# A change to a kernel

A Trainium2 kernel in raw Bass. Each change is traced through the code before it is run; then its result is given, and at the end why.

## The inputs

From the reference program:

~~~python
D_MODEL = 1024
BATCH = 1
SEQ = 256
DEPTH = 1
EPS = 1e-6
HG_HEADS = 8
HG_KDIM = 128
HG_VDIM = 128
HG_CHUNK = 64
HG_WIDTH_K = HG_HEADS * HG_KDIM
HG_WIDTH_V = HG_HEADS * HG_VDIM
MLA_HEADS = 8
MLA_Q_RANK = 384
MLA_KV_RANK = 256
MLA_NOPE = 128
MLA_ROPE = 64
MLA_VDIM = 128
MLA_QK_DIM = MLA_NOPE + MLA_ROPE
ROPE_THETA = 10000.0
Q_BLOCK = 128
N_BRANCH = 2
IN_SPLITS = (HG_WIDTH_K, HG_WIDTH_K, HG_WIDTH_V, HG_WIDTH_V, MLA_Q_RANK, MLA_KV_RANK, MLA_ROPE, D_MODEL, D_MODEL)
IN_COLS = sum(IN_SPLITS)
N_GROUPS = 8
EXPERTS_PER_GROUP = 8
N_EXPERTS = N_GROUPS * EXPERTS_PER_GROUP
TOP_K_IN_GROUP = 2
EXPERT_FF = 512
MOE_BLOCK = 128
HEAD_DIM = 64
MOBA_HEADS = 8
MOBA_BLOCK = 256
MOBA_TOPK = 3
MOBA_Q_CHUNK = 8
DSA_HEADS = 8
DSA_TOPK = 256
DSA_Q_CHUNK = 16
IDX_HEADS = 8
IDX_DIM = 64
MEM_LEN = 256
X_HEADS = 4
X_HEAD_DIM = 128
RMS_EPS = 1e-6
N_BRANCH_2 = 3
MOBA_W = MOBA_HEADS * HEAD_DIM
DSA_W = DSA_HEADS * HEAD_DIM
X_W = X_HEADS * X_HEAD_DIM
NEG_INF = -jnp.inf
def setup_inputs(seed=0):
    out = dict(first_inputs(seed))
    for name, value in second_inputs(seed + 1).items():
        if name != "x":
            out[name + "_2"] = value
    return out
def setup_inputs(seed=0):
    import zlib
    import numpy as np
    out = dict(_drawn_inputs(seed))
    spreads = {}
    factors = {'hg_out_norm_w': 3.606,
     'mla_q_norm_w': 8.0,
     'mla_kv_norm_w': 6.854,
     'router_group_b': 3.869,
     'router_expert_b': 8.0,
     'g_in_2': 5.936,
     'b_merge_2': 8.0,
     'g_mem_2': 8.0}
    for name, (base, spread) in spreads.items():
        noise = np.random.default_rng([zlib.crc32(name.encode()), seed]).standard_normal(out[name].shape)
        drawn = base * np.exp(spread * noise) if base else spread * noise
        out[name] = __import__('jax').numpy.asarray(drawn.astype(out[name].dtype))
    for name, factor in factors.items():
        out[name] = (out[name] * factor).astype(out[name].dtype)
    return out
~~~

## The kernel

This version passes the check below. Parts that the changes do not touch are left out, as marked.

~~~python
from contextlib import ExitStack
import numpy as np
import concourse.bass as bass
from concourse import mybir
F32 = mybir.dt.float32
F32R = mybir.dt.float32r
I32 = mybir.dt.int32
U32 = mybir.dt.uint32
ALU = mybir.AluOpType
ACT = mybir.ActivationFunctionType
AX = mybir.AxisListType
P = 128
S = 256
NT = S // P
D = 1024
KC = D // P
# ... lines 17 to 21 left out
SLOT = 4096
# ... lines 23 to 32 left out
SEL = 128
TOPK = 64
LEVELS = [1, 2, 4, 8, 16, 32, 64]
C_ID, C_EPS, C_VEC, C_CAUS, C_TRI = 0, 128, 136, 336, 464
# ... lines 37 to 42 left out
V_ATT, V_FFN, V_IN2, V_MEM, V_HGN, V_LB0, V_LB1, V_LB, V_OML, V_QN, V_KVN, V_BM, V_FIN, V_MID = (
    0, 8, 16, 24, 32, 40, 48, 56, 64, 72, 75, 80, 104, 112)
def shape_constants():
# ... lines 46 to 52 left out
    for n, b in enumerate(LEVELS[:NSMALL - 1]):
        pair = (r // (2 * b) == q // (2 * b)) & (r % (2 * b) < b) & (q % (2 * b) >= b)
# ... lines 55 to 174 left out
    before = {"hv1": "cl", "cl": "hg0", "hg0": "hg1", "hg1": "ga0", "ga0": "ga1", "ga1": "gb0", "gb0": "gb1"}
# ... lines 176 to 307 left out
    for name, arg, _ in PLAN:
# ... lines 309 to 318 left out
def count_uses():
    n = dict.fromkeys(("P0", "P1", "A", "B"), 0)
    turn = 0
    for name, arg, regions in PLAN:
        use = {}
# ... lines 324 to 337 left out
NC_G = len(CHUNKS_G)
PAIRS = GROUPS // 2
def build(nc, ins, out):
    with ExitStack() as ctx:
        def sb(name, shape, dt=F32):
            return ctx.enter_context(nc.sbuf_tensor(name, shape, dt))
        def sem(name):
            return ctx.enter_context(nc.semaphore(name))
        ring = sb("ring", [P, SLOTS, SLOT])
        X = sb("X", [P, NT, D])
# ... lines 348 to 350 left out
        vec, rbias = consts[:, C_VEC:C_VEC + 128], consts[:, C_VEC + 128:C_CAUS]
        spare = sb("spare", [P, SLOT])
        early = sb("early", [P, 2048])
        rope1 = early[:, 1792:2048].rearrange("p (a n) -> p a n", a=4)
# ... lines 355 to 358 left out
        def area(a, *shape, off=0):
            n = int(np.prod(shape))
            ap = arena[:, a * 2048 + off:a * 2048 + off + n]
            if len(shape) == 1:
                return ap
            names = "abcd"[:len(shape)]
            kw = {names[i]: shape[i] for i in range(len(shape))}
            return ap.rearrange(f"p ({' '.join(names)}) -> p {' '.join(names)}", **kw)
# ... lines 367 to 372 left out
        for b in LEVELS[1:]:
            totals[b] = area(1, HH * S // b, off=HH * S - 2 * (HH * S // b))
# ... lines 375 to 377 left out
        cT = early[:, 0:1280].rearrange("p (a n) -> p a n", a=5)
        kpe2 = early[:, 1280:1536].rearrange("p (t n) -> p t n", t=NT)
        kpeT = early[:, 1536:1792]
        qn, kn, vm = area(0, HH, S), area(1, HH, S), area(3, NT, D)
        qpe, qpeT = area(5, NT, 512), area(5, 4, S, off=1024)
# ... lines 383 to 385 left out
        att_w, xw = area(8, 8, off=2040), area(9, KC, 2 * S)
        xT_raw = xw[:, :, 0:S]
        xjunk = area(0, NT, D)
        ones, root_diag, root_row = area(1, P), area(1, NT, P, off=P), area(1, S, off=3 * P)
# ... lines 390 to 392 left out
        xs = [area(10, KC, SEL, off=1024 * i) for i in range(2)]
        gs, hid, hidT = area(11, FF), area(11, FF, off=512), area(11, 4, P, off=1024)
        selTs = area(11, S, off=1536)
        ysb = area(13, D)
        fifth = area(13, 2, 1024)
        x_squares = area(13, 4, 512)
        selA = area(12, NT, EG, CAP, off=1088)
        selW = area(12, NT, EG, CAP, off=1344)
        L = area(12, NT, 72)
        lrow = area(12, NT, 8, off=256)
        PAD = NEXP + EG
        masked, marked = area(12, NT, NEXP, off=1600), area(12, NT, NEXP, off=1728)
# ... lines 405 to 411 stand in the diff
        xT_mid, junk, junk2 = area(10, KC, S), area(12, NT, D), area(2, NT, D)
        mid_ones, mid_diag, mid_row = area(11, P), area(11, NT, P, off=P), area(11, S, off=3 * P)
        qkT = {"iq": area(2, 4, S), "dq": area(2, 4, S, off=1024), "dk": area(3, 4, S),
               "mq": area(3, 4, S, off=1024), "mk": area(4, 4, S)}
        ikT = area(4, S, off=1024)
        ikr = area(4, NT, P, off=1280)
        iw = area(4, NT, 8, off=1536)
        dv, mv = area(5, NT, 512), area(5, NT, 512, off=1024)
        soft_2, prT_2 = area(6, 2, 1024), area(7, 2, 8, P)
        xqT, xkT = area(8, 4, S), area(13, 4, S, off=1024)
        xva, xvb = (a.rearrange("p (t n) -> p t n", t=NT) for a in (rt_sb[:, 0:512], spare[:, 0:512]))
        ropeA, ropeB = area(9, NT, 512, off=1024), area(13, NT, 512)
        relu_s = area(8, 2, 512, off=1024)
        sg = {"mg": area(10, 4, S), "dg": area(10, 4, S, off=1024), "xg": area(11, 4, S)}
# ... lines 426 to 431 left out
        h_sums["y"] = [area(13, 4, P, off=1536), area(10, 4, P), area(13, 4, P, off=1024), area(10, 4, P, off=512)]
# ... lines 433 to 435 left out
        w_5, w_7, w_8 = ([area(a, 4, 256, off=1024 * i) for i in range(2)] for a in (5, 7, 8))
        first_sums = {n: (w_spare, w_5)[i % 2] for i, n in enumerate(FIRST[:-6])}
        first_sums |= {"wa0": w_7, "wa1": w_8, "wb0": w_7, "wb1": w_8}
        first_sums |= {"wo0": [area(11, 4, 256, off=1024), area(13, 4, 256)],
                       "wo1": [area(10, 4, 256, off=1024), area(11, 4, 256, off=1024)]}
        w_sums = [[x.rearrange("p (k n) -> p k n", k=4) for x in t] for t in
                  ((spare[:, 2560:3584], area(9, 1024), area(11, 1024, off=1024)),
# ... lines 443 to 446 left out
        kept_1, kept_2 = (score[:, 0:256], dmask[:, 0:256]), (early[:, 0:256], early[:, 256:512])
        wa_out = area(5, 4, S)
        wrow, wrow_f = consts[:, C_LEV:C_LEV + D], area(8, D, off=1024)
        ps = {"P0": ctx.enter_context(nc.psum_tensor("psP0", [P, 1024], F32)),
              "P1": ctx.enter_context(nc.psum_tensor("psP1", [P, 1024], F32)),
              "A": ctx.enter_context(nc.psum_tensor("psA", [P, 1024], F32)),
              "B": ctx.enter_context(nc.psum_tensor("psB", [P, 1024], F32))}
# ... lines 454 to 468 left out
        squares, roots = sem("squares"), sem("roots")
# ... lines 470 to 478 left out
        relus = sem("relus")
        rt_max, rt_exp, rt_mask = sem("rt_max"), sem("rt_exp"), sem("rt_mask")
        rt_max2, rt_exp2 = sem("rt_max2"), sem("rt_exp2")
        rounds_ready = sem("rounds_ready")
        chunk_in = [sem(f"chunk_in_{i}") for i in range(4)]
        part_in = sem("part_in")
# ... lines 485 to 490 stand in the diff
        counted = sem("counted")
        xh_made, xh_copied = sem("xh_made"), sem("xh_copied")
        sel_ready, pos_step = sem("sel_ready"), sem("pos_step")
        selW_ready, selT_full, selT_copied = sem("selW_ready"), sem("selT_full"), sem("selT_copied")
        gathered, xs_ready = sem("gathered"), sem("xs_ready")
# ... lines 496 to 512 left out
        def wait_full(e, key, region=None):
            for r, n in USE[key].items():
                if region in (None, r):
                    e.wait_ge(full[r], n)
        def wait_empty(e, key, region=None):
# ... lines 518 to 524 left out
        def may_fill(e, key, region=None):
# ... lines 526 to 528 left out
        def bc(ap, shape, axis):
            return ap.unsqueeze(axis).broadcast_to(shape)
# ... lines 531 to 534 left out
        def unit_ap(name):
            slot, _, _, (_, _, _, cols, kc) = unit_at[name]
            return ring[:, slot, 0:kc * cols].rearrange("p (k n) -> p k n", k=kc)
# ... lines 538 to 574 left out
        def chunk_of(c):
            return held[c % 4], chunk_in[c % 4]
        SCATTER = [(0, 0, 0), (0, 1, 512), (1, 0, 0), (1, 1, 512)]
        def moe_tensor(pe):
            zG, zU = ps["P0"][:, 0:512], ps["P0"][:, 512:1024]
            zY, zA, zH, zS = ps["P1"], ps["A"], ps["B"][:, 0:512], ps["B"][:, 512:768]
            def gather(first=0, to=KC):
                for k in range(first, to):
                    for t in range(NT):
                        mm = pe.matmul(zA[:, k * P:(k + 1) * P], xnf[:, t, k * P:(k + 1) * P],
# ... lines 585 to 592 stand in the diff
                else:
# ... lines 594 to 607 stand in the diff
                for _ in range(n):
                    pe.matmul(ps["B"][:, 768:896], one, one, start=True, stop=True)
            def weights(pair, c, f, j):
                if isinstance(pair, int) and pair == 0 and c == 4 and f == 0 and j < 2:
                    return fifth[:, j]
                return held[c % 4][:, f, j]
            def down(pair, c, half, last=False):
                by_columns = held[c % 4][:, 1].rearrange("p e n -> p (e n)").rearrange("p (h e n) -> p h e n", h=2, e=EG)
                if not last:
                    if isinstance(pair, int) and pair == 0 and c == 4:
                        pe.wait_ge(refill_in, 32)
                    wait_chunk(pair, c)
                elif half == 0:
                    ones_product(4)
                    wait_chunk(pair, c, True)
                for f in range(2):
# ... lines 624 to 628 left out
                    for cols in range(2):
                        if halves and last and cols == 0:
                            pe.wait_ge(third_in, 16)
                        if halves and last and cols == 1:
                            ones_product(3)
                            wait_chunk(pair, c, True)
                        for j in range(EG):
                            mm = pe.matmul(zY[j * CAP:(j + 1) * CAP, cols * 512:(cols + 1) * 512],
                                           hidT[:, 2 * half + f, j * CAP:(j + 1) * CAP],
                                           by_columns[:, cols, j] if halves else
                                           weights(pair, c, f, j)[:, cols * 512:(cols + 1) * 512],
                                           start=(half == 0 and f == 0), stop=(half == 1 and f == 1))
                        if half == 1 and f == 1 and cols == 0:
                            mm.then_inc(y_half, 1)
                mm.then_inc(used, 1)
            def scatter(parts, none=False):
                rows = xnf[:, 0, :] if none else ysb
                for n in parts:
                    t, half, c = SCATTER[n]
                    pe.matmul(zA[:, c:c + 512], selTs[:, t * P:(t + 1) * P],
                              rows[:, half * 512:(half + 1) * 512], start=True, stop=True).then_inc(scattered, 1)
# ... lines 650 to 656 stand in the diff
            def memory_keys(o):
                pe.wait_ge(xk_copied, o) if o else pe.wait_ge(xk_in, 16)
                for k in range(KC):
                    mm = pe.matmul(ps["B"][:, 768:1024], wxk[:, k, o * P:(o + 1) * P], memT[:, k, :],
                                   start=(k == 0), stop=(k == KC - 1))
                mm.then_inc(xk_made, 1)
            def memory_values(t):
                pe.wait_ge(xv_copied, t) if t else pe.wait_ge(xvb_in, 16)
                for k in range(KC):
                    mm = pe.matmul(ps["B"][:, 768:1024], memT[:, k, t * P:(t + 1) * P], wxvb[:, k],
# ... lines 667 to 675 stand in the diff
                for u in range(2):
                    last = end and u == 1
# ... lines 678 to 684 stand in the diff
                    pe.wait_ge(y_copied, it * 2 + 1)
                    pe.wait_ge(selT_copied, it + 1)
                    scatter((0, 1), peeled and it == 0)
                    up(pair, c + 1, zG, xs[u], 1, end)
                    if keys:
                        memory_keys(2 * it - 2)
# ... lines 691 to 693 left out
                    up(pair, c + 2, zU, xs[u], 0, end)
                    if peeled and it == 0:
                        second_head()
                    pe.wait_ge(added, it * 4 + 2)
                    scatter((2, 3), peeled and it == 0)
                    up(pair, c + 3, zU, xs[u], 1, end)
# ... lines 700 to 705 left out
                    gather()
                    if peeled and it == 0:
# ... lines 708 to 721 left out
                    down(pair, c + 4, 0, last)
                    down(pair, c + 5, 1, last)
            wait_empty(pe, ("root_row", "mem"))
            wait_empty(pe, ("rank", 0))
            wait_empty(pe, ("proj", "xva"))
# ... lines 727 to 732 left out
            pe.wait_ge(xs_ready, last * 2 + 2)
# ... lines 734 to 754 left out
        def moe_scalar(act):
# ... lines 756 to 764 left out
            def one_group(it, keys=False, values=False, first=False):
# ... lines 766 to 772 left out
                if first:
                    act.wait_ge(xh_made, 1)
                    act.activation(xva[:, :, P:2 * P], ps["B"][:, 768:1024].rearrange("p (t n) -> p t n", t=NT),
# ... lines 776 to 796 left out
        def route(dve, link, tt):
            iota8 = consts[:, C_IOTA8:C_IOTA8 + 8]
            rev8 = consts[:, C_REV8:C_REV8 + 8]
            other = area(12, NT, 8, off=320)
            place = area(12, NT, 8, off=384)
            rev2 = bc(rev8, [P, NT, 8], 1)
# ... lines 803 to 810 left out
            link(tt(other, rev2, bc(first, [P, NT, 8], 2), ALU.not_equal))
            link(dve.scalar_tensor_tensor(out=masked.rearrange("p t (g e) -> p t g e", g=8), in0=bc(other, [P, NT, 8, 8], 3),
# ... lines 813 to 837 left out
        def weigh(dve, link, tt):
            one0 = area(12, NT, NEXP, off=1856)
# ... lines 840 to 851 left out
                link(dve.scalar_tensor_tensor(out=W[:, t, 0:NEXP], in0=marked[:, t, :], scalar=small[:, 218 + t:219 + t],
                                              in1=one0[:, t, :], op0=ALU.mult, op1=ALU.add))
            link(dve.tensor_copy(W[:, :, NEXP:PAD], W[:, :, 0:EG]))
            link(dve.tensor_scalar(pos[:, :, NEXP:PAD], pos[:, :, 0:EG], -float(CAP), None, ALU.add))
        def select(dve, tt, columns):
            iota = consts[:, C_IOTA:C_IOTA + CAP].unsqueeze(1).unsqueeze(1).broadcast_to([P, NT, EG, CAP])
# ... lines 858 to 878 stand in the diff
                    for u in range(2):
                        it = dve.snap((r * PAIRS + q) * 2 + u)
                        first = q * (2 * EG) + u * EG
                        add(it, 0, 1)
                        dve.wait_ge(sel_ready, it + 1)
                        w4 = W[:, :, bass.ds(first, EG)].unsqueeze(3).broadcast_to([P, NT, EG, CAP])
# ... lines 885 to 892 left out
                        rows(it + 1, xs[1 - u])
# ... lines 894 to 897 left out
            def add_last(n):
                t, half, _ = SCATTER[n]
                dve.wait_ge(scattered, last * 4 + (n + 1))
                dst = X[:, t, half * 512:(half + 1) * 512]
                tt(dst, dst, ps["AB"[t]][:, half * 512:half * 512 + 512], ALU.add).then_inc(added, 1)
            def rows_copy(t):
                r = "AB"[t]
                wait_full(dve, ("norm", "mid"), r)
                tt(xT_mid[:, 4:KC, t * P:(t + 1) * P], ps[r][:, 512:1024].rearrange("p (k n) -> p k n", k=4),
                   bc(vec[:, V_MID + 4:V_MID + KC], [P, 4, P], 2), ALU.mult).then_inc(empty[r], 1)
# ... lines 908 to 918 left out
        def _(sp):
            for n in range(4):
                lo, hi = (0 if n == 0 else 8 + 1024 * n), 8 + 1024 * (n + 1)
                sp.dma_start(first_sb[:, lo:hi], ins[f"first{n}"]).then_inc(xT_in[n], 16)
            sp.dma_start(ring[:, 0, 0:SLOT // 2], ins["u_hf0"]).then_inc(landed[0], 16)
            sp.dma_start(consts[:, 0:C_CAUS], ins["consts"][:, 0:C_CAUS]).then_inc(consts_in, 16)
            for t in range(NT):
                sp.dma_start(X[:, t, :], ins["x"][0][t * P:(t + 1) * P, :]).then_inc(x_in[t], 16)
            def load(units, n):
                name, tensor, c0, cols, kc = units[n]
# ... lines 929 to 935 left out
                dst = ring[:, slot, 0:kc * cols].rearrange("p (k n) -> p k n", k=kc)
                src = ins[f"u_{name}"].rearrange("p (k n) -> p k n", k=kc)
                sp.dma_start(dst, src).then_inc(land, 16)
            for n in range(1, len(UNITS_1)):
                if n == 2:
                    sp.dma_start(consts[:, C_CAUS:NLOADED], ins["consts"][:, C_CAUS:]).then_inc(masks_in, 16)
                if UNITS_1[n][0] == "wb0":
                    wait_full(sp, ("cnorm", 0))
                    sp.wait_ge(roped, 1)
                    sp.dma_start(mem[:, :, :], ins["mem_2"][0].rearrange("(t p) d -> p t d", p=P)).then_inc(mem_in, 16)
                if UNITS_1[n][0] == "wo1":
                    wait_full(sp, ("scores", 2))
                    sp.dma_start(memT.rearrange("p k s -> p (k s)"), ins["memT"]).then_inc(memT_in, 16)
                    sp.dma_start(wxvb, ins["u_xvb"].rearrange("p (k n) -> p k n", k=KC)).then_inc(xvb_in, 16)
                    sp.dma_start(wrow, ins["final_norm_w"].unsqueeze(0).broadcast_to([P, D])).then_inc(row_in, 16)
                load(UNITS_1, n)
                if UNITS_1[n][0] == "wa1":
                    sp.wait_ge(spread, 1)
                    sp.dma_start(rtw[:, :, 0:8], ins["router_group_w"][0].rearrange("(k p) n -> p k n", p=P)).then_inc(rt_in, 16)
                    sp.dma_start(rtw[:, :, 8:72], ins["router_expert_w"][0].rearrange("(k p) n -> p k n", p=P)).then_inc(rt_in, 16)
                    wait_full(sp, ("proj", "gb1"))
                    sp.dma_start(wxk, ins["u_xk"].rearrange("p (k n) -> p k n", k=KC)).then_inc(xk_in, 16)
            def before_chunk(c):
# ... lines 959 to 969 stand in the diff
                    if c == 4:
                        sp.wait_ge(half_used, 1)
                        sp.dma_start(dst[:, SLOT // 2:SLOT], src[:, SLOT // 2:SLOT]).then_inc(refill_in, 16)
# ... lines 973 to 988 stand in the diff
                    sp.wait_ge(used, r * (GROUPS * NC_G) + q * (2 * NC_G) + (c - 2))
                    sp.dma_start(both[c // 2 % 2], source(q * NC_G + c // 2)).then_inc(chunk_in[c % 4], 16)
            def last_pair(r):
                q = PAIRS - 1
                pair_loads(r, q, 8)
                for c in range(8, 2 * NC_G):
                    src, dst = source(q * NC_G + c // 2)[:, c % 2 * 2 * SLOT:(c % 2 + 1) * 2 * SLOT], chunk(c)
                    sp.wait_ge(used, r * (GROUPS * NC_G) + q * (2 * NC_G) + (c - 3))
                    if c < 2 * NC_G - 1:
                        sp.dma_start(dst, src).then_inc(chunk_in[c % 4], 16)
                    else:
                        at = SLOT + SLOT // 2
                        sp.dma_start(dst[:, 0:SLOT], src[:, 0:SLOT]).then_inc(part_in, 16)
                        sp.dma_start(dst[:, SLOT:at], src[:, SLOT:at]).then_inc(third_in, 16)
                        sp.dma_start(dst[:, at:], src[:, at:]).then_inc(chunk_in[c % 4], 16)
# ... lines 1004 to 1014 left out
            for n in range(len(UNITS_2)):
                if n < SLOTS_2:
                    sp.wait_ge(used, rounds * (GROUPS * NC_G) - (1 if n < 2 else 0))
                if UNITS_2[n][0] == "um":
                    sp.wait_ge(index_added, 6)
                    sp.dma_start(wrow_f, ins["g_final_2"].unsqueeze(0).broadcast_to([P, D])).then_inc(row_in, 16)
# ... lines 1021 to 1027 left out
        def _(pool):
# ... lines 1029 to 1031 left out
            wait_full(pool, ("proj", "xva"))
            pool.memset(selTs, 0.0).then_inc(no_rows, 1)
        @block.tensor
        def _(pe):
            def transposes(key, src_of, region, n, done=True):
# ... lines 1037 to 1055 left out
            def rows_out(cols):
                return lambda z: [z[:, t * 512:t * 512 + cols] for t in range(NT)]
            def feats_out(z):
                return [z[:, c * S:(c + 1) * S] for c in range(4)]
            def feature_major(key, name, src, kc=8, c0=0, stride=P):
                w = unit_ap(STEP_UNIT.get(name, name))
                proj(key, name, lambda o, k: w[:, k, c0 + o * stride:c0 + o * stride + P],
                     lambda o, k: src[:, k, :], kc, feats_out)
            def token_major(key, name, src, kc=8, w=None, cols=512):
                w = unit_ap(name) if w is None else w
                proj(key, name, lambda o, k: src[:, k, o * P:(o + 1) * P],
                     lambda o, k: w[:, k], kc, rows_out(cols))
# ... lines 1068 to 1143 left out
            for name, arg, _ in PLAN:
# ... lines 1145 to 1160 left out
                elif name == "proj" and arg == "wo1":
                    wait_unit(pe, arg)
                    def first_columns():
                        wait_empty(pe, ("proj", "wo0"))
# ... lines 1165 to 1168 left out
                    may_fill(pe, ("xT", 1), "A")
                    for i in range(4, KC):
                        tr = pe.transpose(ps["A"][:, i * P:(i + 1) * P], X[:, 0, i * P:(i + 1) * P], ident)
                    tr.then_inc(full["A"], 1)
                elif name == "proj" and arg == "rt":
# ... lines 1174 to 1183 left out
                    wait_empty(pe, ("proj", "wo1"))
# ... lines 1185 to 1193 left out
                elif name == "proj":
                    unit = STEP_UNIT.get(arg, arg)
                    if arg == "xva":
                        pe.wait_ge(xva_in, 16)
# ... lines 1198 to 1201 left out
                    if arg == "wo0":
                        seven_out(key, arg, "y", ("proj", "wb0"), ("proj", "wb1"))
                        continue
                    if arg == "w20":
                        seven_out(key, arg, "z", ("proj", "ux0"), ("proj", "ux1"))
                        continue
                    if arg in FAST:
# ... lines 1209 to 1215 left out
                        continue
                    if arg == "hf0":
                        r = region_of(key)
                        dsts, w = feats_out(ps[r]), ring[:, 0, 0:SLOT // 2].rearrange("p (k n) -> p k n", k=KC)
# ... lines 1220 to 1239 left out
                    elif arg in ("hv0", "hv1", "hg0", "hg1", "cl"):
                        token_major(key, arg, hT)
                    elif arg == "ch":
                        token_major(key, arg, hT, cols=192)
# ... lines 1244 to 1247 left out
                    elif arg in ("uq0p", "uq1p"):
                        w = ring[:, unit_at[unit][0], 0:3 * 768].rearrange("p (k h c) -> p k h c", k=3, h=4)[:, :, :, P:192]
                        token_major(key, arg, cT, kc=3, w=w, cols=256)
                    elif arg in ("kn0", "kn1"):
                        feature_major(key, arg, cT[:, 3:5, :], kc=2, c0=512 * int(arg[2]))
                    elif arg in ("vm0", "vm1"):
                        i = int(arg[2])
                        token_major(key, arg, cT[:, 3:5, :], kc=2, w=unit_ap(unit)[:, :, 512 * i:512 * i + 512])
# ... lines 1256 to 1259 left out
                    elif arg in ("wb0", "wb1"):
# ... lines 1261 to 1263 left out
                    elif arg in ("iq", "dq", "dk", "dv", "mq", "mk", "mv"):
                        if arg == "iq" and upto:
                            pe.wait_ge(raw_copied, upto // 8 + upto // 12)
                            wait_empty(pe, ("norm", "mid"), "A" if upto == 8 else "B")
                        if arg == "dq":
                            wait_empty(pe, ("root_row", "mid"))
                        token_major(key, arg, xT_mid if arg == "iq" else hT)
                    elif arg == "ikw":
                        token_major(key, arg, xT_mid, cols=72)
                    elif arg in ("xq", "mg", "dg", "xg") or arg[:2] == "gl":
# ... lines 1274 to 1280 stand in the diff
                        if arg[2] == "0":
                            wait_empty(pe, ("pv", last))
                        feature_major(key, arg, sg[kind], kc=4, c0=512 * int(arg[2]))
                    elif arg == "w21":
                        wait_empty(pe, ("proj", "ux1"))
                        if upto is None:
                            w = unit_ap(arg)
                            wait_empty(pe, ("scores", 10))
                            for c, z in ((0, ps["A"][:, 0:256]), (256, ps[region_of(key)][:, 512:768])):
# ... lines 1290 to 1293 left out
                        else:
                            token_major(key, arg, gl[0])
                elif name == "level":
# ... lines 1297 to 1312 left out
                    else:
                        may_fill(pe, key)
                        for h in range(HH):
                            mm = pe.matmul(ps["A"][:, h * P:(h + 1) * P], k[:, h, 0:P], q[:, h, P:S],
                                           start=True, stop=True)
                        mm.then_inc(full["A"], 1)
# ... lines 1319 to 1322 left out
                elif name == "hg_out":
# ... lines 1324 to 1328 left out
                    for t, r in enumerate("AB"):
                        may_fill(pe, key, r)
                        for h in range(HH):
                            dst = ps[r][:, h * P:(h + 1) * P]
                            if t:
                                pe.matmul(dst, hattn[:, 2, h, :], hv[:, 0, h * P:(h + 1) * P], start=True, stop=False)
                            mm = pe.matmul(dst, hattn[:, t, h, :], hv[:, t, h * P:(h + 1) * P], start=(t == 0), stop=True)
# ... lines 1336 to 1369 left out
                elif name == "scores":
# ... lines 1371 to 1384 left out
                    for n, (i, hl) in enumerate(pairs):
# ... lines 1386 to 1390 left out
                        dst = ps["A"][:, i * nk:(i + 1) * nk]
# ... lines 1392 to 1400 left out
                    mm.then_inc(full["A"], 1)
# ... lines 1402 to 1405 left out
                elif name == "pv":
# ... lines 1407 to 1415 left out
                    if arg == 9:
                        wait_empty(pe, ("proj", "xva"))
# ... lines 1418 to 1425 left out
                    for i, hl, b in order:
                        h = h0 + hl
                        if kind in ("mla", "cross"):
                            v = vm[:, b, h * P:(h + 1) * P] if kind == "mla" else (xva, xvb)[h // 2][:, b, h % 2 * P:(h % 2 + 1) * P]
                            dst = ps["B"][:, hl * P:(hl + 1) * P]
                        else:
                            v = (dv if kind == "dsa" else mv)[:, b, h * 64:(h + 1) * 64]
                            dst = ps["B"][64 * (h % 2):64 * (h % 2) + 64, (hl // 2) * P:(hl // 2 + 1) * P]
# ... lines 1434 to 1448 left out
        def _(act):
# ... lines 1450 to 1454 left out
            act.dma_start(ints[:, 0:2], ins["places"][:, :]).then_inc(pos_in, 16)
# ... lines 1456 to 1462 left out
            def evac_copy(key, dst, region=None, view=None, func=ACT.Copy, **kw):
                r = region or region_of(key)
                act.wait_ge(full[r], USE[key][r])
                act.activation(dst, view(ps[r]), func, **kw).then_inc(empty[r], 1)
            four = lambda z: z[:, :].rearrange("p (c n) -> p c n", c=4)
            rows = lambda z: z[:, :].rearrange("p (t n) -> p t n", t=2)
            for name, arg, _ in PLAN:
                key = (name, arg)
                if name == "norm" and arg != "mid":
                    if arg == "x":
# ... lines 1473 to 1481 left out
                        act.activation(vec[:, V_LB:V_LB + 8], vec[:, V_LB:V_LB + 8], ACT.Sigmoid).then_inc(lb_sig, 1)
# ... lines 1483 to 1486 left out
                elif name == "xT":
                    if arg == 0:
                        act.activation(small[:, 236:237], eps, ACT.Sqrt)
                        wait_empty(act, ("proj", "wo0"))
# ... lines 1491 to 1500 left out
                    else:
                        wait_empty(act, ("proj", "wo1"))
                        act.activation(x_squares[:, 3], X[:, 1, 512:D], ACT.Square,
                                       accum_out=small[:, 231:232]).then_inc(squares, 1)
# ... lines 1505 to 1703 left out
        def _(dve):
# ... lines 1705 to 1709 left out
            def tt(o, a, b, op):
                return dve.tensor_tensor(o, a, b, op)
# ... lines 1712 to 1717 left out
            rows = lambda z: z[:, :].rearrange("p (t n) -> p t n", t=2)
            def into_T(key, dst, wcol):
                for t, r in enumerate("AB"):
                    dve.wait_ge(full[r], USE[key][r])
                    tt(dst[:, :, t * P:(t + 1) * P], ps[r][:, :].rearrange("p (k n) -> p k n", k=KC),
                       bc(vec[:, wcol:wcol + KC], [P, KC, P], 2), ALU.mult).then_inc(empty[r], 1)
# ... lines 1724 to 1842 left out
            for name, arg, _ in PLAN:
                key = (name, arg)
                if name == "norm" and arg == "x":
# ... lines 1846 to 1856 left out
                    tt(vec[:, V_LB:V_LB + 8], vec[:, V_LB0:V_LB0 + 8], vec[:, V_LB1:V_LB1 + 8], ALU.subtract).then_inc(lb_diff, 1)
                    tt(vec[:, V_MID:V_MID + 8], vec[:, V_IN2:V_IN2 + 8], vec[:, V_FIN:V_FIN + 8], ALU.mult)
                elif name == "root_row":
# ... lines 1860 to 1863 left out
                    if arg == "mem":
                        dve.wait_ge(mem_weighed, 1)
                        tt(memT, memT, bc(row, [P, KC, S], 1), ALU.mult).then_inc(empty[r], 1)
# ... lines 1867 to 1873 left out
                    if arg == "x":
                        half = KC // 2
                        tt(hT[:, 0:half, :], raw[:, 0:half, :], bc(row, [P, half, S], 1), ALU.mult).then_inc(hT_half, 1)
                        tt(hT[:, half:KC, :], raw[:, half:KC, :], bc(row, [P, half, S], 1), ALU.mult).then_inc(empty[r], 1)
                    else:
                        tt(hT[:, :, :], raw[:, :, :], bc(row, [P, KC, S], 1), ALU.mult).then_inc(empty[r], 1)
# ... lines 1880 to 1883 left out
                elif name == "halves" and arg in ("y", "z"):
                    s1, s2, _, s4 = h_sums[arg]
                    n, h = 4 * HALVES.index(arg), Y if arg == "y" else gl[0]
                    wait_empty(dve, ("proj", "wb1" if arg == "y" else "ux1"))
# ... lines 1888 to 1912 left out
                elif name == "proj" and arg == "hf0":
                    wait_full(dve, key)
                    r = region_of(key)
                    tt(pre[:, 0:4, :], four(ps[r]), bc(root_row, [P, 4, S], 1), ALU.mult).then_inc(empty[r], 1)
# ... lines 1917 to 1945 left out
                elif name == "mnorm":
                    dve.wait_ge(memT_in, 16)
                    dve.memset(mid_ones, 1.0)
                    tt(memT, memT, bc(vec[:, V_MEM:V_MEM + KC], [P, KC, S], 2), ALU.mult).then_inc(mem_weighed, 1)
# ... lines 1950 to 2089 left out
                elif name == "cnorm":
# ... lines 2091 to 2095 left out
                    for t, r in enumerate("AB"):
                        dve.wait_ge(full[r], USE[key][r])
                        tt(cT[:, :, t * P:(t + 1) * P], ps[r][:, 0:640].rearrange("p (k n) -> p k n", k=5),
                           bc(vec[:, V_QN:V_QN + 5], [P, 5, P], 2), ALU.mult).then_inc(empty[r], 1)
                elif name == "hg_out":
# ... lines 2101 to 2108 left out
                    for t, r in enumerate("AB"):
                        o3 = hgo[:, t, :].rearrange("p (h n) -> p h n", h=HH)
                        tt(o3, ps[r][:, :].rearrange("p (h n) -> p h n", h=HH),
                           bc(small[:, 144 + 8 * t:152 + 8 * t], [P, HH, P], 2), ALU.mult).then_inc(empty[r], 1)
# ... lines 2113 to 2115 left out
                elif name == "hg_outT":
                    for t, r in enumerate("AB"):
                        dve.wait_ge(full[r], USE[key][r])
                        dve.tensor_scalar(oaT[:, :, t * P:(t + 1) * P], ps[r][:, :].rearrange("p (k n) -> p k n", k=KC),
                                          vec[:, V_HGN:V_HGN + 1], None, ALU.mult).then_inc(empty[r], 1)
                elif name == "index":
                    t, h0, nh = (0, 4 * arg, 4) if arg < 2 else (1, 2 * (arg - 2), 2)
                    nk = P * (t + 1)
                    dst = score[:, 0:P] if t == 0 else score[:, P:384]
                    wait_empty(dve, key)
                    for i in range(nh):
                        bank, at = index_at(i, nk)
                        src = relu_s[:, arg % 2, 256 * bank + at:256 * bank + at + nk]
# ... lines 2129 to 2150 left out
                elif name == "soft":
# ... lines 2152 to 2174 left out
                    x.then_inc(empty["A"], 1)
                    dve.wait_ge(empty["A"], USE["scores", g]["A"])
                    link(dve.tensor_reduce(rsum, s3, AX.X, ALU.max))
                    dve.tensor_scalar(nmax, rsum, -1.0, None, ALU.mult).then_inc(sm_max, 1)
                elif name == "normal":
# ... lines 2180 to 2186 left out
                    tt(s3, s3, bc(rsum, [P, nh, nk], 2), ALU.mult).then_inc(probs, 1)
# ... lines 2188 to 2206 left out
                elif name == "xT":
                    if arg == 0:
                        dve.wait_ge(rt_in, 32)
                        tt(rtw, rtw, bc(vec[:, V_FFN:V_FFN + KC], [P, KC, 72], 2), ALU.mult).then_inc(rt_scaled, 1)
                    elif arg == 2:
                        wait_full(dve, key)
                        dve.tensor_copy(hT[:, 4:KC, P:S], ps["B"][:, 512:1024].rearrange("p (k n) -> p k n", k=4)).then_inc(empty["B"], 1)
                        dve.wait_ge(squares, 1)
# ... lines 2215 to 2240 left out
def laid_out(inputs):
    given = {name: np.ascontiguousarray(inputs[name]) for name in _AS_THEY_ARE}
    for name, tensor, c0, cols, kc in UNITS_1 + UNITS_2 + UNITS_MEM:
# ... lines 2244 to 2279 left out
    for c, (which, half) in enumerate(CHUNKS_G):
        w = np.asarray(inputs[f"expert_{which}"])[0]
        rows = 2 if which == "w2" else 4
# ... lines 2283 to 2289 left out
def kernel(**inputs):
# ... lines 2291 to 2293 left out
    arrays, ins = {}, {}
    for name, a in laid_out(inputs).items():
        arrays[f"in_{name}"] = a
        ins[name] = nc.dram_tensor(f"in_{name}", a.shape, mybir.dt.from_np(a.dtype), kind="ExternalInput").ap()
# ... lines 2298 to 2301 left out
~~~

## The check

Each version is built for the chip and then run in the instruction-level simulator with its race detector on. The run must end, and the outputs must be finite and agree with the reference within bounds. A version can fail by a data race, a semaphore race, a deadlock, NaN or inf, wrong values, a read of memory that it has not written, or a refusal by the build. The simulator fills memory that was never written with NaN and refuses most reads of bytes that still belong to an earlier tile.

## Change 1, to the kernel above

~~~diff
--- before.py
+++ after.py
@@ -405,7 +405,7 @@
         top8, pairs = (small[:, o:o + 16].rearrange("p (t n) -> p t n", t=NT) for o in (160, 176))
         M, W, pos = area(12, NT, NEXP, off=512), area(12, NT, PAD, off=640), area(12, NT, PAD, off=776)
         memT = area(1, KC, S)
-        wxva, wxvb = area(10, 2, KC, P), early[:, :].rearrange("p (k n) -> p k n", k=KC)
+        wxva, wxvh, wxvb = area(10, KC, P), area(10, KC, P, off=1024), early[:, :].rearrange("p (k n) -> p k n", k=KC)
         wxk = spare[:, :].rearrange("p (k n) -> p k n", k=KC)
         mem = area(13, NT, D)
         xm, xo = area(0, NT, D), area(5, NT, D)
@@ -485,6 +485,7 @@
         third_in, half_used, refill_in = sem("third_in"), sem("half_used"), sem("refill_in")
         used, y_half = sem("used"), sem("y_half")
         raw_half, raw_copied = sem("raw_half"), sem("raw_copied")
+        xvh_in, slot_in, gathered_first, xs_first = (sem(n) for n in ("xvh_in", "slot_in", "gathered_first", "xs_first"))
         xva_in, xvb_in, xv_made, xv_copied = sem("xva_in"), sem("xvb_in"), sem("xv_made"), sem("xv_copied")
         rt_in, xk_in, xk_made, xk_copied = sem("rt_in"), sem("xk_in"), sem("xk_made"), sem("xk_copied")
         rt_scaled, ffn_sums, tokens_ready = sem("rt_scaled"), sem("ffn_sums"), sem("tokens_ready")
@@ -585,8 +586,12 @@
                                        selA[:, t].rearrange("p j c -> p (j c)"), start=(t == 0), stop=(t == NT - 1))
                     if k % 4 == 3:
                         mm.then_inc(gathered, 1)
+                    elif to == 2:
+                        mm.then_inc(gathered_first, 1)
             def wait_chunk(pair, c, end=False):
                 if c % 2 and (isinstance(pair, int) and pair == 0):
+                    if c == 3:
+                        pe.wait_ge(slot_in, 16)
                     pe.wait_ge(chunk_in[c % 4], 16 * (c // 4 + 1))
                 elif c % 2 and end and c >= 8:
                     pe.wait_ge(chunk_in[c % 4], 64)
@@ -594,14 +599,17 @@
                     pe.wait_ge(chunk_in[(c - c % 2) % 4], pair * 48 + 16 * (c // 4 + 1))
             def up(pair, c, z, x, half, end=False):
                 wait_chunk(pair, c, end)
+                initial = isinstance(pair, int) and pair == 0 and c == 0
                 for k in range(4):
+                    if initial and k == 2:
+                        pe.wait_ge(xs_ready, 1)
                     for j in range(EG):
                         mm = pe.matmul(z[j * CAP:(j + 1) * CAP, :], x[:, 4 * half + k, j * CAP:(j + 1) * CAP],
                                        held[c % 4][:, k // 2, j, (k % 2) * 512:(k % 2 + 1) * 512],
                                        start=(half == 0 and k == 0), stop=(half == 1 and k == 3))
-                    if isinstance(pair, int) and pair == 0 and c == 0 and k == 1:
+                    if initial and k == 1:
                         mm.then_inc(half_used, 1)
-                        gather(6, KC)
+                        gather(4, KC)
                 mm.then_inc(used, 1)
             def ones_product(n):
                 one = consts[:, C_ONE:C_ONE + P]
@@ -650,7 +658,8 @@
             wait_empty(pe, ("proj", "rt"))
             pe.wait_ge(tokens_ready, 1)
             pe.wait_ge(sel_ready, 1)
-            gather(0, 6)
+            gather(0, 2)
+            gather(2, 4)
             pe.wait_ge(rounds_ready, 1)
             rounds = pe.value_load(ints[0:1, 2:3], min_val=0, max_val=S // CAP - 1) + 1
             pe.wait_ge(no_rows, 1)
@@ -667,9 +676,10 @@
                                    start=(k == 0), stop=(k == KC - 1))
                 mm.then_inc(xv_made, 1)
             def second_head():
+                pe.wait_ge(xvh_in, 16)
                 for t in range(NT):
                     for k in range(KC):
-                        mm = pe.matmul(ps["B"][:, 768 + t * P:768 + (t + 1) * P], memT[:, k, t * P:(t + 1) * P], wxva[:, 1, k],
+                        mm = pe.matmul(ps["B"][:, 768 + t * P:768 + (t + 1) * P], memT[:, k, t * P:(t + 1) * P], wxvh[:, k],
                                        start=(k == 0), stop=(k == KC - 1))
                 mm.then_inc(xh_made, 1)
             def two_groups(pair, peeled=False, end=False):
@@ -678,7 +688,10 @@
                     it = 2 * pair + u if peeled else pe.snap(pair * 2 + u)
                     keys, values = peeled and it in (1, 2), peeled and it == 3
                     c = NC_G * u
-                    pe.wait_ge(xs_ready, it * 2 + 1)
+                    if peeled and it == 0:
+                        pe.wait_ge(xs_first, 1)
+                    else:
+                        pe.wait_ge(xs_ready, it * 2 + 1)
                     pe.wait_ge(gate_read, it + 1)
                     up(pair, c, zG, xs[u], 0, end)
                     pe.wait_ge(xs_ready, it * 2 + 2)
@@ -858,21 +871,25 @@
             p4 = pos[:, :, columns].unsqueeze(3).broadcast_to([P, NT, EG, CAP])
             tt(selA, iota, p4, ALU.is_equal).then_inc(sel_ready, 1)
         def experts(dve, link, tt):
+            dve.wait_ge(gathered_first, 1)
+            tt(xs[0][:, 0:2, :], ps["A"][:, 0:256].rearrange("p (k n) -> p k n", k=2),
+               bc(vec[:, V_FFN:V_FFN + 2], [P, 2, SEL], 2), ALU.mult).then_inc(xs_first, 1)
             dve.wait_ge(rounds_ready, 1)
             rounds = dve.value_load(ints[0:1, 2:3], min_val=0, max_val=S // CAP - 1) + 1
             one_up(dve, "dve")
-            def rows(it, x):
+            def rows(it, x, done=0):
                 for h in range(2):
+                    k0, k1 = max(4 * h, done), 4 * h + 4
                     dve.wait_ge(gathered, it * 2 + (h + 1))
-                    tt(x[:, 4 * h:4 * h + 4, :], ps["A"][:, 512 * h:512 * h + 512].rearrange("p (k n) -> p k n", k=4),
-                       bc(vec[:, V_FFN + 4 * h:V_FFN + 4 * h + 4], [P, 4, SEL], 2), ALU.mult).then_inc(xs_ready, 1)
+                    tt(x[:, k0:k1, :], ps["A"][:, P * k0:P * k1].rearrange("p (k n) -> p k n", k=k1 - k0),
+                       bc(vec[:, V_FFN + k0:V_FFN + k1], [P, k1 - k0, SEL], 2), ALU.mult).then_inc(xs_ready, 1)
             def add(it, *parts):
                 for n in parts:
                     t, half, c = SCATTER[n]
                     dve.wait_ge(scattered, it * 4 + (n + 1))
                     dst = X[:, t, half * 512:(half + 1) * 512]
                     tt(dst, dst, ps["A"][:, c:c + 512], ALU.add).then_inc(added, 1)
-            rows(0, xs[0])
+            rows(0, xs[0], done=2)
             weigh(dve, link, tt)
             with dve.Fori(0, rounds) as r:
                 with dve.Fori(0, PAIRS) as q:
@@ -959,11 +976,22 @@
                 if c < 2:
                     wait_empty(sp, ("proj", ("wa1", "wb1")[c]))
                 else:
-                    wait_full(sp, ("proj", {2: "wb1", 3: "wo1"}[c]))
+                    wait_full(sp, ("proj", "wb1"))
             def chunk(c):
                 return held[c % 4].rearrange("p a e n -> p (a e n)")
             def source(m):
                 return ins["experts"][m] if isinstance(m, int) else ins["experts"][bass.ds(m, 1)].rearrange("a p n -> p (a n)")
+            def initial_slots():
+                src, dst = source(1)[:, 2 * SLOT:4 * SLOT], chunk(3)
+                xva = ins["u_xva"].rearrange("p (h k n) -> p h k n", h=2, k=KC)
+                wait_full(sp, ("proj", "wo0"))
+                sp.dma_start(dst[:, 0:SLOT // 2], src[:, 0:SLOT // 2]).then_inc(slot_in, 16)
+                wait_full(sp, ("proj", "wo1"))
+                sp.dma_start(wxva, xva[:, 0]).then_inc(xva_in, 16)
+                sp.dma_start(dst[:, SLOT // 2:], src[:, SLOT // 2:]).then_inc(chunk_in[3], 16)
+                sp.dma_start(wxvh, xva[:, 1]).then_inc(xvh_in, 16)
+                sp.wait_ge(squares, 1)
+                sp.dma_start(fifth.rearrange("p e n -> p (e n)"), source(2)[:, 0:SLOT // 2]).then_inc(refill_in, 16)
             def first_pair():
                 for c in range(2 * NC_G):
                     src, dst = source(c // 2)[:, c % 2 * 2 * SLOT:(c % 2 + 1) * 2 * SLOT], chunk(c)
@@ -973,16 +1001,14 @@
                         sp.wait_ge(used, 1)
                         sp.dma_start(dst[:, SLOT:], src[:, SLOT:]).then_inc(chunk_in[0], 16)
                         continue
-                    if c < 4:
+                    if c == 3:
+                        initial_slots()
+                        continue
+                    if c < 3:
                         before_chunk(c)
-                        if c == 3:
-                            sp.dma_start(wxva, ins["u_xva"].rearrange("p (h k n) -> p h k n", h=2, k=KC)).then_inc(xva_in, 16)
                     else:
                         sp.wait_ge(used, c - 3)
                     sp.dma_start(dst, src).then_inc(chunk_in[c % 4], 16)
-                    if c == 3:
-                        sp.wait_ge(squares, 1)
-                        sp.dma_start(fifth.rearrange("p e n -> p (e n)"), source(2)[:, 0:SLOT // 2]).then_inc(refill_in, 16)
             both = [arena[:, 2 * 2048:10 * 2048], ring[:, :, :].rearrange("p a n -> p (a n)")]
             def pair_loads(r, q, to=2 * NC_G):
                 for c in range(0, to, 2):
@@ -1274,7 +1300,7 @@
                         feature_major(key, arg, hT)
                     elif arg == "xva":
                         wait_empty(pe, ("root_row", "mem"))
-                        token_major(key, arg, memT, w=wxva[:, 0], cols=P)
+                        token_major(key, arg, memT, w=wxva, cols=P)
                     elif arg[0] == "u":
                         kind = {"m": "mg", "d": "dg", "x": "xg"}[arg[1]]
                         last = {"m": 8, "d": 5, "x": 10}[arg[1]]
~~~

### Trace

1. The hunks in order.
 - Names: `wxva` becomes `area(10, KC, P)` (columns 0..1023) and `wxvh` becomes `area(10, KC, P, off=1024)`.
 - Semaphores: `xvh_in`, `slot_in`, `gathered_first` and `xs_first` are new.
 - `gather`: a new increment of `gathered_first` when `to == 2`.
 - `wait_chunk`: chunk 3 of pair 0 also waits `slot_in`.
 - `up`: the first use waits `xs_ready` 1 before k=2, and its inner gather is (4, KC).
 - The opening gather becomes (0, 2) then (2, 4), in `ps["A"]`.
 - `second_head` waits `xvh_in` and reads `wxvh`.
 - `two_groups`: iteration 0 waits `xs_first`.
 - `experts` and `rows`: an early DVE evacuation of `ps["A"][:, 0:256]`, with the remaining columns later.
 - SP: `initial_slots` splits chunk 3 and the xva weights into separate DMAs.
 - The xva projection reads `wxva` without an index.

2. Names in area 10. The old `area(10, 2, KC, P)` had half 0 at columns 0..1023 and half 1 at 1024..2047, and the new names cover the same bytes. `xs[0]` shares columns 0..1023 with `wxva`, and `xs[1]` shares the rest with `wxvh`. Both DMA operands are [P, 8, 128], and their source is `xva[:, 0]` or `xva[:, 1]` with the same shape. The shapes agree.

3. Is `wxvh` overwritten before it is read? `second_head` waits `xvh_in` 16 and runs in iteration 0 before the second gather. DVE writes `xs[1]` in `rows(1, xs[1])` only after `gathered` reaches 3 and 4, which come from that later gather. TensorE matmuls complete in program order, so the writes come after. The `xva` projection waits `xva_in` 16, and `xs[0]` is written only after gathers that follow `wait_empty(pe, ("proj", "xva"))`. Both are closed.

4. Area 10 before those loads. `first_sums["wo1"]` lies at `area(10, 4, 256, off=1024)` and `h_sums["y"]` at columns 0..1023. Both weight DMAs are issued after `wait_full(sp, ("proj", "wo1"))`, the wait that stood before the old combined load.

5. Chunk 3. `initial_slots` writes `dst[:, 0:SLOT // 2]` (2048 columns) after wo0 is full, and columns 2048..8191 after wo1 is full. From `both`, chunk 3 would be ring slots 2 and 3, so the early piece is the first half of slot 2. Whether wo0 was the last unit there depends on `unit_at`, which is left out. `chunk_in[3]` still gets 16 from this chunk, and `slot_in` gets 16 of its own. `wait_chunk(0, 3)` waits both before any read, so no separate semaphore is shared by two in-flight DMAs here.

6. The fifth piece. `sp.wait_ge(squares, 1)` still precedes the DMA into `fifth`, and `refill_in` still receives 16 from it and 16 from the chunk 4 half. `down` waits 32. The counts hold.

7. Does the new order deadlock? PE issues gather(0,2) and gather(2,4), waits `rounds_ready`, then reaches iteration 0. That waits `xs_first` 1, which DVE gives after `gathered_first` with no wait on `rounds_ready` before it. PE then runs k=0 and k=1 of `up`, increments `half_used`, issues gather(4,8) and waits `xs_ready` 1. DVE gives this in `rows(0, xs[0], done=2)` after `gathered` 1, which came at k=3 in gather(2,4). For h=1, k0=4 and k1=8, with `gathered` 2 given at k=7. After that `xs_ready` is 2, as iteration 0 expects. No cycle appears in the printed lines.

8. Column arithmetic in `rows` with done=2. For h=0, k0 = max(0, 2) = 2, and `ps["A"][:, 256:512]` is viewed as two groups of 128 into `x[:, 2:4, :]`. For h=1 it is `[:, 512:1024]` as four groups. Later calls have done=0 and reproduce the old ranges. VectorE takes one PSUM input plus `vec` in SBUF, which is legal.

9. What exactly does `gathered_first` 1 certify? The conditional stands inside `for k` and outside `for t`. In `gather(0, 2)` the trips are:
 - k=0, t=0,1: writes `zA[:, 0:128]`; k % 4 is 0 and `to == 2` holds, so `gathered_first` becomes 1.
 - k=1, t=0,1: writes `zA[:, 128:256]`; k % 4 is 1, so `gathered_first` becomes 2.
 DVE executes `dve.wait_ge(gathered_first, 1)` and then reads `ps["A"][:, 0:256]`. The wait is met at the end of k=0. The two k=1 matmuls into columns 128..255 are ordered by nothing against the read. The earlier DVE waits concern `selA` and routing, and the gather itself starts only after `sel_ready`. So DVE can read columns 128..255 before or while the PE writes them.

10. Would a wait that covered both trips leave it clean? Right behind, with no wait between, PE issues `gather(2, 4)`, writing columns 256..511. A bank is 512 fp32 columns, so columns 0..511 of `psA` are one bank, on all four quadrants since `selA` is 128 wide in the output columns and the output has 128 partitions. DVE reads columns 0..255 of that bank then. The Trainium skill's PSUM page states that a TensorE write and a VectorE read of one bank and quadrant at once is a collision even at disjoint columns. PE's next wait, `rounds_ready`, comes after these matmuls, and `xs_first` later still. Nothing orders the read against them. The removed form had DVE read bank 0 only after k=3, while PE wrote k=4,5 in bank 1, so this exposure is new.

11. The gather(4, KC) inside `up` writes bank 1 (columns 512..1023), while DVE evacuates columns 256..511 in bank 0. That pairing does not collide. Scatter writes bank 0 after the existing waits for `xs_ready` 2.

12. Weighing. The opening DVE read is unordered against the k=1 matmuls on its own bytes and against the k=2,3 matmuls in its bank. This holds on every schedule, since no semaphore edge exists. It comes before any wrong output could be compared, and the values might also suffer. The early slot load stays unproved because its unit map is unseen, and a fault there would be of the same kind. The forecast is a data race on `psA` at the first evacuation in `experts`.

Verdict before the run: it fails with a data race (chance of passing: 4 in 100).

### Result

The version failed with a data race.

~~~text
PsumBankConflict: PSUM bank conflict (core 0): DVE READ(psA) and the earlier PE WRITE(psA) both use PSUM bank 4, partitions 0-31, and nothing orders them: the earlier instruction is PE instruction #1565 and engine DVE is only synchronized with PE instructions through #1559.
Prior Instruction I-2255 :  PE Matmult out=[dt.float32@psA_set+384:[[1024, 128], [1, 128]]] in=[dt.float32@arena_set+25792:[[28672, 128], [1, 128]], dt.float32@arena_set+1408:[[28672, 128], [1, 128]]] start_tensor_calc=False stop_tensor_calc=True tile_size=(128, 128) tile_position=(0, 0)  update:S[gathered]++1
Current Instruction I-6332 : DVE TensorTensor wait:S[gathered_first]>=1 out=[dt.float32@arena_set+20480:[[28672, 128], [1, 256]]] in=[dt.float32@psA_set:[[1024, 128], [1, 256]], dt.float32@consts_sb_set+144:[[1952, 128], [1, 2], [0, 128]]] op=AluOpType.mult  update:S[xs_first]++1
~~~

## Trying a fix

Steps 9 and 10 found it. PE #1559, where DVE's knowledge ends, is `gather(0, 2)` at k=0, t=1; #1565, the `psA+384` write that updates `gathered`, is `gather(2, 4)` at k=3, t=1. The reader is I-6332 on bank 4. Both the count and the order need mending.

~~~diff
--- before.py
+++ after.py
@@ -587,5 +587,5 @@
                     if k % 4 == 3:
                         mm.then_inc(gathered, 1)
-                    elif to == 2:
+                    elif to == 2 and k == 1:
                         mm.then_inc(gathered_first, 1)
             def wait_chunk(pair, c, end=False):
@@ -660,4 +660,5 @@
             pe.wait_ge(sel_ready, 1)
             gather(0, 2)
+            pe.wait_ge(xs_first, 1)
             gather(2, 4)
             pe.wait_ge(rounds_ready, 1)
~~~

`gathered_first` now rises once, after both column groups are written, and `xs_first` is given by the DVE instruction that read them, so `gather(2, 4)` starts after that read. DVE needs nothing from `gather(2, 4)` before it in the printed lines, so no cycle appears. The main risk is a fault hidden behind this one: the early load of chunk 3 after `wo0`, whose ring slot rests on left-out lines. That keeps the forecast only moderately favourable. Chance of passing: 72 in 100.

The patched version passed the check.

The run confirms that the two edits together clear the fault and that the earlier `xs_first` wait makes no deadlock; it tests neither edit alone, and the patched version was not run on a chip. The patch cures the fault. It gives up the overlap of `gather(2, 4)` with the first evacuation, and makes the `xs_first` wait in `two_groups` redundant. The printed lines show no other place to mend.

## Why change 1 failed

The rule is the Trainium skill's PSUM page's and the message's: two engines on one bank and quadrant must be ordered, disjoint columns included. Before the change, the first read of psA in `experts` waited for `gathered` after k=3, and the gather trips that followed wrote the other bank. That page says a real overlap raises `PSUM_COLLISION` and readers mostly get wrong data. The early wait could also read columns 128..255 before they are written. A chip is exposed to both (not run).

The trace in hindsight. The forecast of the trace was right. Steps 9 and 10 decided it. The patched version has neither fault.

Step 3 is false in "only after gathers that follow `wait_empty(pe, ("proj", "xva"))`": the opening gathers stand at lines 650 to 656, before that wait at line 726, and the first writes of `xs[0]` follow those gathers. What would order these writes after the projection's reads of `wxva` is TensorE's program order, if the projection comes before the gathers; the lines that settle this are left out.

Step 11 says too little in "Scatter writes bank 0": `SCATTER` has c = 0, 512, 0, 512, so each pair of scatters writes both banks of psA.

Step 5 left the early slot load unproved, because the unit map is left out. The patched version keeps that load, so the check accepts it. It also keeps the split weight loads and the wait order of step 7, with one more wait for `xs_first` in front of `gather(2, 4)`.

To carry over. When an evacuation is split to start earlier, find which loop trip makes the first increment, and check that the matmuls issued after the signalled one stay out of the PSUM bank and quadrants being read, or are ordered after the read by a wait.
